# A change to a kernel

A Trainium2 kernel in Tile. Each change is traced through the code before it is run; then its result is given, and at the end why.

## The inputs

From the reference program:

~~~python
D_MODEL = 2048
BATCH = 1
SEQ = 256
DEPTH = 2
N_EVEN = (DEPTH + 1) // 2
N_ODD = DEPTH // 2
CONV_DIM = D_MODEL // 2
CONV_GROUPS = 16
CONV_WIDTH = 3
DIFF_HEADS = 8
DIFF_D = (D_MODEL // 2) // (2 * DIFF_HEADS)
DIFF_V = 2 * DIFF_D
DIFF_QK = DIFF_HEADS * 2 * DIFF_D
HYB_IN = 3 * CONV_DIM + 2 * DIFF_QK + DIFF_HEADS * DIFF_V
HYB_OUT = CONV_DIM + DIFF_HEADS * DIFF_V
FOX_HEADS = 16
FOX_D = D_MODEL // FOX_HEADS
FOX_IN = 3 * D_MODEL + FOX_HEADS
D_FF = 4 * D_MODEL
Q_BLOCK = 128
EPS = 1e-6
kernel_name = "hybrid_shortconv_diffattn_fox_sqrelu"
_drawn_inputs = setup_inputs
def setup_inputs(seed: int = 0) -> dict:
    key = jax.random.key(seed)
    ks = jax.random.split(key, 20)
    nrm = jax.random.normal
    f32 = jnp.float32
    D = D_MODEL
    return {
        "x": nrm(ks[0], (BATCH, SEQ, D), f32),
        "norm1_g": 1.0 + 0.02 * nrm(ks[1], (DEPTH, D), f32),
        "norm2_g": 1.0 + 0.02 * nrm(ks[2], (DEPTH, D), f32),
        "hyb_w_in": nrm(ks[3], (N_EVEN, D, HYB_IN), f32) * D ** -0.5,
        "hyb_conv_w": nrm(ks[4], (N_EVEN, CONV_WIDTH, CONV_DIM), f32) * CONV_WIDTH ** -0.5,
        "hyb_dq_g": 1.0 + 0.02 * nrm(ks[5], (N_EVEN, DIFF_D), f32),
        "hyb_dk_g": 1.0 + 0.02 * nrm(ks[6], (N_EVEN, DIFF_D), f32),
        "hyb_lq1": 0.1 * nrm(ks[7], (N_EVEN, DIFF_D), f32),
        "hyb_lk1": 0.1 * nrm(ks[8], (N_EVEN, DIFF_D), f32),
        "hyb_lq2": 0.1 * nrm(ks[9], (N_EVEN, DIFF_D), f32),
        "hyb_lk2": 0.1 * nrm(ks[10], (N_EVEN, DIFF_D), f32),
        "hyb_subln_g": 1.0 + 0.02 * nrm(ks[11], (N_EVEN, DIFF_V), f32),
        "hyb_w_out": nrm(ks[12], (N_EVEN, HYB_OUT, D), f32) * HYB_OUT ** -0.5,
        "fox_w_in": nrm(ks[13], (N_ODD, D, FOX_IN), f32) * D ** -0.5,
        "fox_b_f": 3.0 + 0.5 * nrm(ks[14], (N_ODD, FOX_HEADS), f32),
        "fox_q_g": 1.0 + 0.02 * nrm(ks[15], (N_ODD, FOX_D), f32),
        "fox_k_g": 1.0 + 0.02 * nrm(ks[16], (N_ODD, FOX_D), f32),
        "fox_w_out": nrm(ks[17], (N_ODD, D, D), f32) * D ** -0.5,
        "mlp_w1": nrm(ks[18], (DEPTH, D, D_FF), f32) * D ** -0.5,
        "mlp_w2": nrm(ks[19], (DEPTH, D_FF, D), f32) * D_FF ** -0.5,
    }
def setup_inputs(seed=0):
    import zlib
    import numpy as np
    out = dict(_drawn_inputs(seed))
    spreads = {}
    factors = {'norm2_g': 2.74,
     'hyb_dq_g': 5.763,
     'hyb_dk_g': 5.745,
     'hyb_lk1': 200.0,
     'hyb_lq2': 8.0,
     'hyb_lk2': 8.0,
     'hyb_subln_g': 5.418,
     'fox_q_g': 105.232,
     'fox_k_g': 105.605,
     'hyb_lq1': 64.0,
     'fox_b_f': 26.384}
    for name, (base, spread) in spreads.items():
        noise = np.random.default_rng([zlib.crc32(name.encode()), seed]).standard_normal(out[name].shape)
        drawn = base * np.exp(spread * noise) if base else spread * noise
        out[name] = __import__('jax').numpy.asarray(drawn.astype(out[name].dtype))
    for name, factor in factors.items():
        out[name] = (out[name] * factor).astype(out[name].dtype)
    return out
~~~

## The kernel

This version passes the check below.

~~~python
import math
from contextlib import ExitStack
import concourse.bass as bass
import concourse.tile as tile
from concourse import mybir
from concourse._compat import with_exitstack
F32 = mybir.dt.float32
F32R = mybir.dt.float32r
AF = mybir.ActivationFunctionType
ALU = mybir.AluOpType
AX = mybir.AxisListType
PSUM = bass.MemoryType.PSUM
DRAM = bass.MemoryType.DRAM
P = 128
D = 2048
KT = D // P
CW = 512
NCH = D // CW
EPS = 1e-6
NEG = -1e30
@with_exitstack
def trunk_kernel(
    ctx: ExitStack,
    tc: tile.TileContext,
    x, norm1_g, norm2_g, hyb_w_in, hyb_conv_w, hyb_dq_g, hyb_dk_g,
    hyb_lq1, hyb_lk1, hyb_lq2, hyb_lk2, hyb_subln_g, hyb_w_out,
    fox_w_in, fox_b_f, fox_q_g, fox_k_g, fox_w_out, mlp_w1, mlp_w2, eye,
    out,
):
    nc = tc.nc
    const = ctx.enter_context(tc.tile_pool(name="const", bufs=1))
    resid = ctx.enter_context(tc.tile_pool(name="resid", bufs=1))
    actp = ctx.enter_context(tc.tile_pool(name="actp", bufs=9))
    wraw = ctx.enter_context(tc.tile_pool(name="wraw", bufs=3))
    wspl = ctx.enter_context(tc.tile_pool(name="wspl", bufs=3))
    qkv = ctx.enter_context(tc.tile_pool(name="qkv", bufs=2))
    work = ctx.enter_context(tc.tile_pool(name="work", bufs=2))
    small = ctx.enter_context(tc.tile_pool(name="small", bufs=2))
    dram = ctx.enter_context(tc.tile_pool(name="dram", bufs=1, space=DRAM))
    accp = ctx.enter_context(tc.tile_pool(name="accp", bufs=4, space=PSUM))
    tpp = ctx.enter_context(tc.tile_pool(name="tpp", bufs=4, space=PSUM))
    xall = resid.tile([P, NCH, 2, CW], F32, name="xr")
    xr = [xall[:, n] for n in range(NCH)]
    xv = x[0].rearrange("(t p) d -> p t d", p=P)
    ident = const.tile([P, P], F32, name="ident")
    nc.scalar.dma_start(ident, eye)
    grow = work.tile([P, 2 * P], F32, name="y")[:32, :P]
    nc.sync.dma_start(grow, norm1_g.rearrange("l (k p) -> (l k) p", p=P))
    for t in range(2):
        nc.sync.dma_start(xr[0][:, t, :], xv[:, t, 0:CW])
    nc.scalar.preload_act_table_set("natural_log_exp_and_others")
    g1 = const.tile([P, 32], F32, name="g1")
    ps = tpp.tile([P, CW], F32, name="tp")
    nc.tensor.transpose(ps[:, :32], grow, ident[:32, :32])
    nc.scalar.copy(g1, ps[:, :32])
    NROW = 61
    sv = const.tile([P, NROW], F32, name="sv")
    def gcol(which, l, kt):
        c = l * KT + kt
        return g1[:, c:c + 1] if which == 0 else sv[:, c:c + 1]
    pending = []
    late = []
    def flush():
        while late:
            late.pop(0)()
    def step():
        while pending:
            try:
                next(pending[0])
                return True
            except StopIteration:
                pending.pop(0)
        return False
    def until(done):
        while not done():
            assert step()
    def rsqrt(out_t, ss, inv_n, n):
        v = small.tile([P, n], F32, name=f"rv{n}")
        nc.vector.tensor_scalar(v, ss, inv_n, EPS, ALU.mult, ALU.add)
        y = small.tile([P, n], F32, name=f"ry{n}")
        nc.scalar.activation(y, v, AF.Ln)
        nc.scalar.activation(y, y, AF.Exp, scale=-0.5)
        t = small.tile([P, n], F32, name=f"rt{n}")
        nc.vector.tensor_tensor(t, y, y, ALU.mult)
        nc.vector.scalar_tensor_tensor(t, t, -0.5, v, ALU.mult, ALU.mult)
        nc.vector.scalar_tensor_tensor(out_t, t, 1.5, y, ALU.add, ALU.mult)
    class ActT:
        def __init__(self, row):
            self.row = row
            self.left = 4
            self.both = actp.tile([P, 4, 2, 2 * P], F32R, name="act")
            self.hi = self.both[:, :, 0, :]
            self.lo = self.both[:, :, 1, :]
        def split(self, sel, src, scalar, n):
            hi, lo = self.hi[sel], self.lo[sel]
            if scalar is None:
                nc.scalar.copy(hi, src)
                nc.vector.tensor_tensor(lo, src, hi.bitcast(F32), ALU.subtract)
            else:
                nc.scalar.activation(hi, src, AF.Copy, scale=scalar)
                nc.vector.scalar_tensor_tensor(lo, src, scalar, hi.bitcast(F32), ALU.mult, ALU.subtract)
            self.left -= n
    def split_w(src, shape=(4, CW), parts=1):
        n = src.shape[1]
        wh = wspl.tile([P, *shape], F32R, name="wh")[:, :n]
        wl = wspl.tile([P, *shape], F32R, name="wl")[:, :n]
        for i in range(parts):
            s = slice(i * n // parts, (i + 1) * n // parts)
            nc.scalar.copy(wh[:, s], src[:, s])
            nc.vector.tensor_tensor(wl[:, s], src[:, s], wh[:, s].bitcast(F32), ALU.subtract)
        return wh, wl
    def gemm(acts, w, c0, first=False):
        acc = []
        total = 4 * len(acts)
        i = 0
        for ai, a in enumerate(acts):
            raw = wraw.tile([P, 4, CW], F32, name="raw")
            src = w[a.row:a.row + CW, c0:c0 + CW].rearrange("(k p) n -> p k n", p=P)
            if first and ai == 0:
                for h in range(2):
                    nc.sync.dma_start(raw[:, 2 * h:2 * h + 2, :], src[:, 2 * h:2 * h + 2, :])
            else:
                nc.sync.dma_start(raw, src)
            wh, wl = split_w(raw, parts=2 if first else 1)
            if i == 0:
                flush()
                acc += [accp.tile([P, CW], F32, name="acc") for _ in range(2)]
            until(lambda: a.left <= 0)
            for h in range(2):
                for t in range(2):
                    ts = slice(t * P, (t + 1) * P)
                    for k in (2 * h, 2 * h + 1):
                        st, sp = i + k == 0, i + k == total - 1
                        nc.tensor.matmul(acc[t], a.hi[:, k, ts], wh[:, k, :], start=st, stop=False)
                        nc.tensor.matmul(acc[t], a.hi[:, k, ts], wl[:, k, :], start=False, stop=False)
                        nc.tensor.matmul(acc[t], a.lo[:, k, ts], wh[:, k, :], start=False, stop=sp)
                step()
            i += 4
        return acc
    class Norm:
        def __init__(self, which, l):
            self.which, self.l = which, l
            self.ss = small.tile([P, 2, NCH], F32, name="nss", bufs=3)
            self.acts = [ActT(n * CW) for n in range(NCH)]
            self.rstd = None
        def chunk(self, n):
            a = self.acts[n]
            for j in range(4):
                ps = tpp.tile([P, CW], F32, name="tp")
                for t in range(2):
                    nc.tensor.transpose(ps[:, t * P:(t + 1) * P], xr[n][:, t, j * P:(j + 1) * P], ident)
                a.split((slice(None), j), ps[:, :2 * P], gcol(self.which, self.l, 4 * n + j), 1)
                if j == 1:
                    yield
            for t in range(2):
                junk = work.tile([P, CW], F32, name="junk")
                nc.scalar.activation(junk, xr[n][:, t, :], AF.Square, accum_out=self.ss[:, t, n:n + 1])
            if n == NCH - 1:
                s = small.tile([P, 2], F32, name="nsum")
                nc.vector.tensor_reduce(s, self.ss, AX.X, ALU.add)
                self.rstd = small.tile([P, 2], F32, name="rstd", bufs=3)
                rsqrt(self.rstd, s, 1.0 / D, 2)
            yield
        def finish(self):
            until(lambda: self.rstd is not None)
        def r(self, t):
            self.finish()
            return self.rstd[:, t:t + 1]
    qk_tile = []
    def proj(nm, w, c0, name, first=False):
        acc = gemm(nm.acts, w, c0, first)
        if name == "q":
            qk_tile.append(qkv.tile([P, 4, CW], F32, name="qk"))
        o = qkv.tile([P, 2, CW], F32, name="v") if name == "v" else \
            qk_tile[-1][:, (0 if name == "q" else 2):(2 if name == "q" else 4), :]
        for t in range(2):
            nc.scalar.activation(o[:, t, :], acc[t], AF.Copy, scale=nm.r(t))
        return o
    lam_init = 0.8 - 0.6 * math.exp(-0.3 * 0)
    gains = const.tile([P, 3], F32, name="gains")
    mask = const.tile([P, 3 * P], F32, name="mask")
    ones = const.tile([P, P], F32, name="ones")
    triu = const.tile([P, P], F32, name="triu")
    nlam = const.tile([P, 1], F32, name="nlam")
    bfb = const.tile([P, 16], F32, name="bfb")
    GP = 16 * 32 + 96
    gw = const.tile([P, KT, 16], F32, name="gw")
    gws = const.tile([P, GP], F32R, name="gws")
    def setup():
        rows = work.tile([P, 2 * P], F32, name="y")[:, :P]
        lv = work.tile([P, 12 * P], F32, name="ob", bufs=1)[:, :2 * P].rearrange("p (v d) -> p v d", v=4)
        nc.scalar.dma_start(rows[0:32], norm2_g.rearrange("l (k p) -> (l k) p", p=P))
        nc.scalar.dma_start(rows[32:56], hyb_conv_w[0].rearrange("w (k p) -> (w k) p", p=P))
        for c in range(0, P, 64):
            nc.scalar.dma_start(rows[56:57, c:c + 64], hyb_dq_g)
            nc.scalar.dma_start(rows[57:58, c:c + 64], hyb_dk_g)
        nc.scalar.dma_start(rows[58:59], hyb_subln_g)
        nc.scalar.dma_start(rows[59:60], fox_q_g)
        nc.scalar.dma_start(rows[60:61], fox_k_g)
        for i, v in enumerate((hyb_lq1, hyb_lk1, hyb_lq2, hyb_lk2)):
            nc.scalar.dma_start(lv[:, i, :], v.broadcast_to([P, 64]))
        nc.scalar.dma_start(bfb, fox_b_f.broadcast_to([P, 16]))
        nc.scalar.dma_start(gw, fox_w_in[0, :, 3 * D:3 * D + 16].rearrange("(k p) n -> p k n", p=P))
        nc.gpsimd.memset(mask, 0.0)
        for b in (0, 2):
            nc.gpsimd.affine_select(
                out=mask[:, b * P:(b + 1) * P], in_=mask[:, b * P:(b + 1) * P], pattern=[[-1, P]],
                compare_op=ALU.is_ge, fill=NEG, base=0, channel_multiplier=1)
        nc.gpsimd.memset(ones, 1.0)
        nc.gpsimd.affine_select(
            out=triu, in_=ones, pattern=[[1, P]], compare_op=ALU.is_ge, fill=0.0, base=0,
            channel_multiplier=-1)
        yield
        yield
        ps = tpp.tile([P, CW], F32, name="tp")
        nc.tensor.transpose(ps[:, :NROW], rows[:NROW, :], ident[:NROW, :NROW])
        nc.vector.tensor_copy(sv, ps[:, :NROW])
        nc.vector.scalar_tensor_tensor(gains[:, 0:1], sv[:, 56:57], 64.0 ** -0.5, sv[:, 57:58], ALU.mult, ALU.mult)
        nc.vector.scalar_tensor_tensor(gains[:, 1:2], sv[:, 59:60], 128.0 ** -0.5, sv[:, 60:61], ALU.mult, ALU.mult)
        nc.vector.tensor_scalar(gains[:, 2:3], sv[:, 58:59], 1.0 - lam_init, None, ALU.mult)
        yield
        lp = work.tile([P, 2, P], F32, name="y")[:, :, :64]
        nc.vector.tensor_tensor(lp, lv[:, 0::2, :], lv[:, 1::2, :], ALU.mult)
        ls = small.tile([P, 2], F32, name="ls", bufs=1)
        nc.vector.tensor_reduce(ls, lp, AX.X, ALU.add)
        nc.scalar.activation(ls, ls, AF.Exp)
        nc.vector.tensor_tensor(nlam, ls[:, 1:2], ls[:, 0:1], ALU.subtract)
        nc.vector.tensor_scalar(nlam, nlam, -lam_init, None, ALU.add)
        yield
    def head_norm(tiles, hd):
        g = CW // hd
        m = len(tiles) * 2 * g
        ss = small.tile([P, m], F32, name=f"hss{m}")
        for i, q in enumerate(tiles):
            for t in range(2):
                sq = work.tile([P, CW], F32, name="junk")
                nc.scalar.activation(sq, q[:, t, :], AF.Square)
                nc.vector.tensor_reduce(
                    ss[:, (2 * i + t) * g:(2 * i + t + 1) * g],
                    sq.rearrange("p (h d) -> p h d", d=hd), AX.X, ALU.add)
            yield
        rs = small.tile([P, m], F32, name=f"hrs{m}")
        rsqrt(rs, ss, 1.0 / hd, m)
        for i, q in enumerate(tiles):
            for t in range(2):
                v = q[:, t, :].rearrange("p (h d) -> p h d", d=hd)
                s = rs[:, (2 * i + t) * g:(2 * i + t + 1) * g]
                nc.vector.tensor_tensor(v, v, s.unsqueeze(2).broadcast_to([P, g, hd]), ALU.mult)
        yield
    def qk_transposed(q, k, h, gain):
        ps = tpp.tile([P, CW], F32, name="tp")
        hs = slice(h * P, (h + 1) * P)
        for i, s in enumerate((q, k)):
            for t in range(2):
                o = (2 * i + t) * P
                nc.tensor.transpose(ps[:, o:o + P], s[:, t, hs], ident)
        qk = work.tile([P, 2, 2 * P], F32, name="qkT")
        nc.scalar.activation(qk[:, 0, :], ps[:, :2 * P], AF.Copy, scale=gain)
        nc.vector.tensor_copy(qk[:, 1, :], ps[:, 2 * P:])
        return qk
    SEG = (slice(0, P), slice(P, 3 * P))
    def prob_transposed(p):
        ps = tpp.tile([P, CW], F32, name="tp")
        for b in range(3):
            nc.tensor.transpose(ps[:, b * P:(b + 1) * P], p[:, b * P:(b + 1) * P], ident)
        pT = work.tile([P, 3 * P], F32, name="pT")
        nc.scalar.copy(pT, ps[:, :3 * P])
        return pT
    STAGES = [("T", 0), ("S", 0), ("T", 1), ("S", 1), ("P", 0), ("T", 2), ("A", 0), ("S", 2),
              ("P", 1), ("T", 3), ("A", 1), ("S", 3), ("P", 2), ("A", 2), ("P", 3), ("A", 3)]
    def diff_attention(q, k, v, a):
        yield from head_norm((q, k), 64)
        o = work.tile([P, 12 * P], F32, name="ob", bufs=1)[:, :2 * CW].rearrange("p (t d) -> p t d", t=2)
        qk, pr, pT = {}, {}, {}
        for stage, h in STAGES:
            hs = slice(h * P, (h + 1) * P)
            if stage == "T":
                qk[h] = qk_transposed(q, k, h, gains[:, 0:1])
            elif stage == "S":
                s = work.tile([P, 2, 3 * P], F32, name="s")
                for m in range(2):
                    ms = slice(64 * m, 64 * m + 64)
                    ps = tpp.tile([P, CW], F32, name="tp")
                    nc.tensor.matmul(ps[:, 0:P], qk[h][ms, 0, 0:P], qk[h][ms, 1, 0:P], start=True, stop=True)
                    nc.tensor.matmul(
                        ps[:, P:3 * P], qk[h][ms, 0, P:2 * P], qk[h][ms, 1, :], start=True, stop=True)
                    nc.vector.tensor_tensor(s[:, m, :], ps[:, :3 * P], mask, ALU.add)
                mx = small.tile([P, 2, 2], F32, name="mx")
                rs = small.tile([P, 2, 2], F32, name="rs")
                for t in range(2):
                    nc.vector.tensor_reduce(mx[:, t, :], s[:, :, SEG[t]], AX.X, ALU.max, negate=True)
                for t in range(2):
                    for m in range(2):
                        nc.scalar.activation(
                            s[:, m, SEG[t]], s[:, m, SEG[t]], AF.Exp, bias=mx[:, t, m:m + 1],
                            accum_out=rs[:, t, m:m + 1])
                ri = small.tile([P, 2, 2], F32, name="ri")
                nc.vector.reciprocal(ri, rs)
                nc.vector.tensor_scalar(ri[:, :, 1], ri[:, :, 1], nlam, None, ALU.mult)
                for t in range(2):
                    nc.vector.tensor_scalar(s[:, 1, SEG[t]], s[:, 1, SEG[t]], ri[:, t, 1:2], None, ALU.mult)
                    nc.vector.scalar_tensor_tensor(
                        s[:, 0, SEG[t]], s[:, 0, SEG[t]], ri[:, t, 0:1], s[:, 1, SEG[t]], ALU.mult, ALU.add)
                pr[h] = s[:, 0, :]
            elif stage == "P":
                pT[h] = prob_transposed(pr[h])
            else:
                po = tpp.tile([P, CW], F32, name="tp")
                nc.tensor.matmul(po[:, 0:P], pT[h][:, 0:P], v[:, 0, hs], start=True, stop=True)
                nc.tensor.matmul(po[:, P:2 * P], pT[h][:, P:2 * P], v[:, 0, hs], start=True, stop=False)
                nc.tensor.matmul(po[:, P:2 * P], pT[h][:, 2 * P:3 * P], v[:, 1, hs], start=False, stop=True)
                nc.scalar.copy(o[:, :, hs], po[:, :2 * P].rearrange("p (t d) -> p t d", t=2))
            yield
        yield from head_norm((o,), P)
        for h in range(0, 4, 2):
            ps = tpp.tile([P, CW], F32, name="tp")
            for j in range(2):
                for t in range(2):
                    c = (2 * j + t) * P
                    nc.tensor.transpose(ps[:, c:c + P], o[:, t, (h + j) * P:(h + j + 1) * P], ident)
            a.split((slice(None), slice(h, h + 2)), ps.rearrange("p (k t) -> p k t", k=2), gains[:, 2:3], 2)
            yield
    def conv_mixer(c, u, b, half, a):
        for t in range(2):
            nc.vector.tensor_tensor(c[:, t, :], c[:, t, :], u[:, t, :], ALU.mult)
        yield
        for j in range(4):
            js = slice(j * P, (j + 1) * P)
            ps = tpp.tile([P, CW], F32, name="tp")
            for i, s in enumerate((c, b)):
                for t in range(2):
                    o = (2 * i + t) * P
                    nc.tensor.transpose(ps[:, o:o + P], s[:, t, js], ident)
            z = work.tile([P, 2 * P + 2], F32, name="z")
            nc.vector.memset(z[:, 0:2], 0.0)
            nc.scalar.copy(z[:, 2:], ps[:, :2 * P])
            def wcol(w):
                i = 32 + w * 8 + half * 4 + j
                return sv[:, i:i + 1]
            y = work.tile([P, 2 * P], F32, name="y")
            nc.vector.tensor_scalar(y, z[:, 0:2 * P], wcol(0), None, ALU.mult)
            nc.vector.scalar_tensor_tensor(y, z[:, 1:2 * P + 1], wcol(1), y, ALU.mult, ALU.add)
            nc.vector.scalar_tensor_tensor(y, z[:, 2:2 * P + 2], wcol(2), y, ALU.mult, ALU.add)
            nc.vector.tensor_tensor(y, ps[:, 2 * P:], y, ALU.mult)
            a.split((slice(None), j), y, None, 1)
            yield
    fc = const.tile([P, 2, 16], F32, name="fc")
    fcd = dram.tile([16, 2 * P], F32, name="fcd")
    def forget_gates(nm):
        wv = gws[:, :KT * 32].rearrange("p (k n) -> p k n", n=32)
        nc.scalar.copy(gws[:, KT * 32:], ones[:, :96])
        nc.scalar.copy(wv[:, :, 0:16], gw)
        nc.vector.tensor_tensor(wv[:, :, 16:32], gw, wv[:, :, 0:16].bitcast(F32), ALU.subtract)
        yield
        acc = tpp.tile([P, CW], F32, name="tp")
        for kt in range(KT):
            a = nm.acts[kt // 4]
            lw = gws[:, kt * 32:kt * 32 + P]
            nc.tensor.matmul(acc[:, :2 * P], lw, a.hi[:, kt % 4, :], start=kt == 0, stop=False)
            nc.tensor.matmul(acc[:, :2 * P], lw, a.lo[:, kt % 4, :], start=False, stop=kt == KT - 1)
            if kt % 8 == 7:
                yield
        ft = work.tile([P, 2 * P], F32, name="y")[:32, :]
        nc.vector.tensor_copy(ft, acc[:32, :2 * P])
        yield
        ps = tpp.tile([P, CW], F32, name="tp")
        for t in range(2):
            nc.tensor.transpose(ps[:, t * 32:(t + 1) * 32], ft[:, t * P:(t + 1) * P], ident[:32, :32])
        f = small.tile([P, 2, 32], F32, name="ff", bufs=1)
        nc.vector.tensor_copy(f, ps[:, :64].rearrange("p (t h) -> p t h", t=2))
        nm.finish()
        z = small.tile([P, 2, 16], F32, name="fz", bufs=1)
        nc.vector.tensor_tensor(z, f[:, :, 0:16], f[:, :, 16:32], ALU.add)
        for t in range(2):
            nc.vector.scalar_tensor_tensor(z[:, t, :], z[:, t, :], nm.r(t), bfb, ALU.mult, ALU.add)
        e = small.tile([P, 2, 16], F32, name="fe", bufs=1)
        u = small.tile([P, 2, 16], F32, name="fu", bufs=1)
        d = small.tile([P, 2, 16], F32, name="fd", bufs=1)
        nc.vector.tensor_scalar(e, z, -1.0, None, ALU.mult)
        nc.vector.tensor_tensor(e, e, z, ALU.min)
        nc.scalar.activation(e, e, AF.Exp)
        nc.vector.tensor_scalar(u, e, 1.0, None, ALU.add)
        nc.vector.scalar_tensor_tensor(d, u, -1.0, e, ALU.add, ALU.subtract)
        r = small.tile([P, 2, 16], F32, name="fr", bufs=1)
        nc.vector.reciprocal(r, u)
        nc.vector.tensor_tensor(d, d, r, ALU.mult)
        nc.scalar.activation(u, u, AF.Ln)
        nc.vector.tensor_tensor(u, u, d, ALU.subtract)
        lf = small.tile([P, 2, 16], F32, name="flf", bufs=1)
        nc.vector.scalar_tensor_tensor(lf, z, 0.0, u, ALU.min, ALU.subtract)
        yield
        yield
        yield
        ps = tpp.tile([P, CW], F32, name="tp")
        nc.tensor.matmul(ps[:, 0:16], triu, lf[:, 0, :], start=True, stop=True)
        nc.tensor.matmul(ps[:, 16:32], ones, lf[:, 0, :], start=True, stop=False)
        nc.tensor.matmul(ps[:, 16:32], triu, lf[:, 1, :], start=False, stop=True)
        nc.vector.tensor_copy(fc, ps[:, :32].rearrange("p (t h) -> p t h", t=2))
        yield
        ps = tpp.tile([P, CW], F32, name="tp")
        for t in range(2):
            nc.tensor.transpose(ps[:16, t * P:(t + 1) * P], fc[:, t, :], ident)
        ct = work.tile([P, 2 * P], F32, name="y")[:16, :]
        nc.vector.tensor_scalar(ct, ps[:16, :2 * P], -1.0, None, ALU.mult)
        nc.scalar.dma_start(fcd, ct)
        yield
    def fox_attention(q, k, v, g, a):
        bias = work.tile([P, 12 * P], F32, name="ob", bufs=1).rearrange("p (h b t) -> p h b t", h=4, b=3)
        src = fcd[4 * g:4 * g + 4, :].unsqueeze(0)
        nc.scalar.dma_start(bias[:, :, 0, :], src[:, :, 0:P].broadcast_to([P, 4, P]))
        nc.scalar.dma_start(
            bias[:, :, 1:3, :].rearrange("p h b t -> p h (b t)"), src.broadcast_to([P, 4, 2 * P]))
        tri = mask[:, 0:P].unsqueeze(1).broadcast_to([P, 4, P])
        for b in (0, 2):
            nc.gpsimd.tensor_tensor(bias[:, :, b, :], bias[:, :, b, :], tri, ALU.add)
        bv = bias.rearrange("p h b t -> p h (b t)")
        yield from head_norm((q, k), P)
        qk, pr, pT = {}, {}, {}
        for stage, h in STAGES:
            hs = slice(h * P, (h + 1) * P)
            if stage == "T":
                qk[h] = qk_transposed(q, k, h, gains[:, 1:2])
            elif stage == "S":
                ps = tpp.tile([P, CW], F32, name="tp")
                nc.tensor.matmul(ps[:, 0:P], qk[h][:, 0, 0:P], qk[h][:, 1, 0:P], start=True, stop=True)
                nc.tensor.matmul(ps[:, P:3 * P], qk[h][:, 0, P:2 * P], qk[h][:, 1, :], start=True, stop=True)
                s = work.tile([P, 2, 3 * P], F32, name="s")[:, 0, :]
                mx = small.tile([P, 2], F32, name="fmx")
                rs = small.tile([P, 2], F32, name="frs")
                for t in range(2):
                    nc.vector.scalar_tensor_tensor(
                        s[:, SEG[t]], bv[:, h, SEG[t]], fc[:, t, 4 * g + h:4 * g + h + 1], ps[:, SEG[t]],
                        ALU.add, ALU.add)
                    nc.vector.tensor_reduce(mx[:, t:t + 1], s[:, SEG[t]], AX.X, ALU.max, negate=True)
                    nc.scalar.activation(
                        s[:, SEG[t]], s[:, SEG[t]], AF.Exp, bias=mx[:, t:t + 1], accum_out=rs[:, t:t + 1])
                ri = small.tile([P, 2], F32, name="fri")
                nc.vector.reciprocal(ri, rs)
                for t in range(2):
                    nc.vector.tensor_scalar(s[:, SEG[t]], s[:, SEG[t]], ri[:, t:t + 1], None, ALU.mult)
                pr[h] = s
            elif stage == "P":
                pT[h] = prob_transposed(pr[h])
            else:
                po = tpp.tile([P, CW], F32, name="tp")
                nc.tensor.matmul(po[:, 0:2 * P], v[:, 0, hs], pT[h][:, 0:2 * P], start=True, stop=False)
                nc.tensor.matmul(po[:, P:2 * P], v[:, 1, hs], pT[h][:, 2 * P:3 * P], start=False, stop=True)
                a.split((slice(None), h), po[:, :2 * P], None, 1)
            yield
    def out_proj(acts, w, nxt):
        for part in (acts[:-1], acts[-1:]):
            for n in range(NCH):
                acc = gemm(part, w, n * CW)
                for t in range(2):
                    nc.vector.tensor_tensor(xr[n][:, t, :], acc[t], xr[n][:, t, :], ALU.add)
                if len(part) == 1:
                    pending.append(nxt.chunk(n))
    def gemm_t(acts, w, c0):
        acc = []
        for c in range(2):
            raw = wraw.tile([P, 8, 2 * P], F32, name="raw")
            r0 = c * 8 * P
            nc.sync.dma_start(raw, w[r0:r0 + 8 * P, c0:c0 + 2 * P].rearrange("(k p) n -> p k n", p=P))
            wh, wl = split_w(raw, (8, 2 * P))
            if c == 0:
                flush()
                acc += [accp.tile([P, CW], F32, name="acc") for _ in range(2)]
            for h in range(2):
                a = acts[2 * c + h]
                until(lambda: a.left <= 0)
                for f in range(2):
                    fs = slice(f * P, (f + 1) * P)
                    for k in range(4):
                        st = c + h + k == 0
                        nc.tensor.matmul(
                            acc[f], wh[:, 4 * h + k, fs], a.both[:, k, :, :].rearrange("p s t -> p (s t)"), start=st, stop=False)
                    for k in range(4):
                        sp = (c, h, k) == (1, 1, 3)
                        nc.tensor.matmul(acc[f][:, 2 * P:], wl[:, 4 * h + k, fs], a.hi[:, k, :], start=False, stop=sp)
                step()
        return acc
    KINDS = "SCSCSCCC"
    class PairS:
        def __init__(self):
            self.t = actp.tile([P, 8, 2, P], F32R, name="act")
        def fill(self, f):
            nc.vector.tensor_tensor(f[:, 4:6], f[:, 0:2], f[:, 1:4:2], ALU.subtract)
            nc.vector.tensor_tensor(f[:, 6], f[:, 5], f[:, 0], ALU.subtract)
            nc.vector.tensor_tensor(f[:, 7], f[:, 2], f[:, 6], ALU.add)
            nc.scalar.copy(self.t[:, :, 0, :], f)
            nc.vector.tensor_tensor(self.t[:, :, 1, :], f, self.t[:, :, 0, :].bitcast(F32), ALU.subtract)
        def part(self, i):
            return self.t[:, i, 0, :], self.t[:, i, 1, :]
    class PairC:
        def __init__(self, t):
            self.t = t
        def fill(self, f):
            f = f[:, :4].rearrange("p (k t) n -> p k (t n)", k=2)
            nc.scalar.copy(self.t[:, :, 0, :], f)
            nc.vector.tensor_tensor(self.t[:, :, 1, :], f, self.t[:, :, 0, :].bitcast(F32), ALU.subtract)
        def part(self, k, t):
            ts = slice(t * P, (t + 1) * P)
            return self.t[:, k, 0, ts], self.t[:, k, 1, ts]
    def hidden(nm, w, c0):
        pairs, half = [], None
        for i, kind in enumerate(KINDS):
            acc = gemm_t(nm.acts, w, c0 + 2 * i * P)
            if kind == "S":
                p = PairS()
            elif half is not None:
                p, half = PairC(half), None
            elif "C" in KINDS[i + 1:]:
                t = actp.tile([P, 4, 2, 2 * P], F32R, name="act")
                p, half = PairC(t[:, :2]), t[:, 2:]
            else:
                p = PairC(qkv.tile([P, 2, 2, 2 * P], F32R, name="v"))
            pairs.append(p)
            def take(acc=acc, p=p):
                f = qkv.tile([P, 4, CW], F32, name="qk")[:, :2].rearrange("p a (f n) -> p (a f) n", n=P)
                for j in range(2):
                    fj = f[:, 2 * j:2 * j + 2].rearrange("p t n -> p (t n)")
                    nc.scalar.copy(fj, acc[j][:, 2 * P:])
                    nc.vector.tensor_tensor(fj, acc[j][:, :2 * P], fj, ALU.add)
                f4 = f[:, :4].rearrange("p t n -> p (t n)")
                nc.vector.scalar_tensor_tensor(f4, f4, 0.0, f4, ALU.max, ALU.mult)
                p.fill(f)
            late.append(take)
        return pairs
    def products(acc, a, b, started, last):
        nc.tensor.matmul(acc, a[0], b[0], start=not started, stop=False)
        nc.tensor.matmul(acc, a[0], b[1], start=False, stop=False)
        nc.tensor.matmul(acc, a[1], b[0], start=False, stop=last)
    def gemm_pair(pairs, w, r0, n, r2, done):
        B = {}
        live = set()
        for i, (kind, p) in enumerate(zip(KINDS, pairs)):
            raw = wraw.tile([P, 4, CW], F32, name="raw")
            nc.sync.dma_start(
                raw.rearrange("p (k h) n -> p k (h n)", k=2),
                w[r0 + 2 * i * P:r0 + 2 * (i + 1) * P, n * CW:(n + 2) * CW].rearrange("(k p) n -> p k n", p=P))
            more = KINDS[i + 1:]
            if kind == "S":
                T = qkv.tile([P, 4, CW], F32, name="qk")
                nc.vector.tensor_tensor(
                    T[:, 0:2], raw[:, 1:3], raw[:, 0:1].broadcast_to([P, 2, CW]), ALU.add)
                nc.vector.tensor_tensor(T[:, 2], T[:, 1], raw[:, 1], ALU.add)
                nc.vector.tensor_tensor(T[:, 3], T[:, 2], raw[:, 3], ALU.add)
                wa, wb = split_w(raw[:, 1:4]), split_w(T)
            else:
                wa = split_w(raw)
            if i == 0:
                flush()
                for nm in ("P2", "Q3", "Q4", "X"):
                    B[nm] = accp.tile([P, CW], F32, name="acc")
                for nm in ("P1", "Q5", "P7", "P6"):
                    B[nm] = tpp.tile([P, CW], F32, name="tp")
            def mul(bank, a, ws, j, last):
                products(B[bank], a, (ws[0][:, j, :], ws[1][:, j, :]), bank in live, last)
                live.add(bank)
            if kind == "S":
                for bank, f, ws, j in (
                        ("P1", 0, wa, 0), ("P2", 2, wa, 2), ("Q3", 7, wa, 1),
                        ("Q5", 5, wb, 0), ("P7", 4, wb, 1), ("P6", 6, wb, 2), ("Q4", 3, wb, 3)):
                    mul(bank, p.part(f), ws, j, "S" not in more and bank in ("P1", "Q5", "P7", "P6"))
            else:
                for k in range(2):
                    for bank, t, h in (("P2", 0, 1), ("Q3", 0, 0), ("X", 1, 0), ("Q4", 1, 1)):
                        mul(bank, p.part(k, t), wa, 2 * k + h, not more and k == 1)
            if i == KINDS.rindex("S") + 1:
                E = qkv.tile([P, 4, CW], F32, name="qk")
                nc.scalar.copy(E[:, 3], B["P1"])
                nc.vector.tensor_tensor(E[:, 2], B["P6"], E[:, 3], ALU.add)
                nc.vector.tensor_tensor(E[:, 1], B["P7"], E[:, 2], ALU.add)
                nc.vector.tensor_tensor(
                    E[:, 0:3:2], B["Q5"].unsqueeze(1).broadcast_to([P, 2, CW]), E[:, 1:3], ALU.subtract)
                for t in (1, 0):
                    x2 = xall[:, n:n + 2, t, :]
                    e = E[:, 2 - 2 * t:4 - 2 * t]
                    nc.vector.scalar_tensor_tensor(x2, e, r2[:, t:t + 1], x2, ALU.mult, ALU.add)
                done(0)
            step()
        def final():
            for bank, m, t in (("P2", n + 1, 0), ("Q3", n, 0), ("X", n, 1), ("Q4", n + 1, 1)):
                nc.vector.scalar_tensor_tensor(
                    xr[m][:, t, :], B[bank], r2[:, t:t + 1], xr[m][:, t, :], ALU.mult, ALU.add)
                done(1, m, t)
        late.append(final)
    def mlp(nm, l, nxt):
        ov = out[0].rearrange("(t p) d -> p t d", p=P)
        r2 = None
        for g in range(4):
            pairs = hidden(nm, mlp_w1[l], g * D)
            if g == 0:
                r2 = small.tile([P, 2], F32, name="r2", bufs=3)
                for t in range(2):
                    nc.vector.tensor_tensor(r2[:, t:t + 1], nm.r(t), nm.r(t), ALU.mult)
            for n in (0, 2):
                def done(stage, m=None, t=None, n=n, g=g):
                    if g != 3:
                        return
                    if nxt is None:
                        if stage == 1:
                            q = nc.sync if t == 0 else nc.scalar
                            q.dma_start(ov[:, t, m * CW:(m + 1) * CW], xr[m][:, t, :])
                    elif n == 2 and stage == 0:
                        pending.extend([nxt.chunk(0), nxt.chunk(1)])
                    elif n == 2 and (m, t) == (n + 1, 1):
                        pending.extend([nxt.chunk(2), nxt.chunk(3)])
                gemm_pair(pairs, mlp_w2[l], g * D, n, r2, done)
        if nxt is None:
            flush()
    def load_x(n):
        if n > 0:
            nc.sync.dma_start(xr[n], xv[:, :, n * CW:(n + 1) * CW])
        yield from nm.chunk(n)
    nm = Norm(0, 0)
    pending += [load_x(n) for n in range(NCH)] + [setup()]
    w = hyb_w_in[0]
    C = 1024
    acts = []
    for g in range(2):
        q = proj(nm, w, 3 * C + g * CW, "q", first=g == 0)
        k = proj(nm, w, 4 * C + g * CW, "k")
        v = proj(nm, w, 5 * C + g * CW, "v")
        acts.append(ActT(C + g * CW))
        pending.append(diff_attention(q, k, v, acts[-1]))
    for g in range(2):
        c = proj(nm, w, C + g * CW, "q")
        u = proj(nm, w, 2 * C + g * CW, "k")
        b = proj(nm, w, g * CW, "v")
        acts.append(ActT(g * CW))
        pending.append(conv_mixer(c, u, b, g, acts[-1]))
    nm2 = Norm(1, 0)
    out_proj(acts, hyb_w_out[0], nm2)
    nm = Norm(0, 1)
    mlp(nm2, 0, nm)
    w = fox_w_in[0]
    acts = []
    for g in range(4):
        q = proj(nm, w, g * CW, "q")
        if g == 0:
            pending.append(forget_gates(nm))
        k = proj(nm, w, D + g * CW, "k")
        v = proj(nm, w, 2 * D + g * CW, "v")
        acts.append(ActT(g * CW))
        pending.append(fox_attention(q, k, v, g, acts[-1]))
    nm2 = Norm(1, 1)
    out_proj(acts, fox_w_out[0], nm2)
    mlp(nm2, 1, None)
_INS = ["x", "norm1_g", "norm2_g", "hyb_w_in", "hyb_conv_w", "hyb_dq_g", "hyb_dk_g",
        "hyb_lq1", "hyb_lk1", "hyb_lq2", "hyb_lk2", "hyb_subln_g", "hyb_w_out",
        "fox_w_in", "fox_b_f", "fox_q_g", "fox_k_g", "fox_w_out", "mlp_w1", "mlp_w2"]
_OUTS = [((1, 256, 2048), "float32")]
def kernel(**inputs):
    import numpy as _np
    import concourse.bacc as _bacc
    import concourse.tile as _tile
    from concourse import mybir as _mybir
    from concourse.bass_utils import run_bass_kernel_spmd as _run
    nc = _bacc.Bacc("TRN2", target_bir_lowering=False, num_devices=1, dynamic_dma_scratch_size=1024)
    arrays, args = {}, []
    for name in _INS:
        a = _np.ascontiguousarray(inputs[name])
        arrays[f"in_{name}_dram"] = a
        args.append(nc.dram_tensor(f"in_{name}_dram", a.shape, _mybir.dt.from_np(a.dtype), kind="ExternalInput").ap())
    arrays["eye_dram"] = _np.eye(P, dtype=_np.float32)
    args.append(nc.dram_tensor("eye_dram", (P, P), _mybir.dt.float32, kind="ExternalInput").ap())
    for i, (shape, dtype) in enumerate(_OUTS):
        dt = _mybir.dt.from_np(_np.dtype(dtype))
        args.append(nc.dram_tensor(f"out_{i}_dram", shape, dt, kind="ExternalOutput").ap())
    with _tile.TileContext(nc) as tc:
        trunk_kernel(tc, *args)
    r = _run(nc, [arrays], core_ids=[0])
    got = tuple(r.results[0][f"out_{i}_dram"] for i in range(len(_OUTS)))
    return got[0]
~~~

## The check

Each version is built for the chip and then run in the instruction-level simulator with its race detector on. The run must end, and the outputs must be finite and agree with the reference within bounds. A version can fail by a data race, a semaphore race, a deadlock, NaN or inf, wrong values, a read of memory that it has not written, or a refusal by the build. The simulator fills memory that was never written with NaN and refuses most reads of bytes that still belong to an earlier tile. Tile gives a tile its slot at its first write; tiles of one tag take their slots in the order in which the code first writes them, while other ready work may be reordered; a deadlock over slots is found when the kernel is built. The race detector takes semaphore waits and drains, with what follows from them, as order. Queue order serves between TensorE's matmuls and transposes, except in the row-tile case below; on another engine it does not order a compute instruction's write after an earlier compute instruction's read, whatever the distance. It also counts as data races, when nothing orders them, two engines on one PSUM bank and 32-partition quadrant, reads included; two matmuls from different row tiles of one tiling mode into one bank and quadrant; and two Pool instructions in which different Q7 cores both read or both write the same 16 partitions, the cores being counted from each operand's start partition. A wait on an engine's compute instruction covers its earlier compute instructions. Most reads of SBUF or PSUM bytes last written under another tensor's name are refused, padding included.

## Change 1, to the kernel above

~~~diff
--- before.py
+++ after.py
@@ -184,8 +184,6 @@
     nlam = const.tile([P, 1], F32, name="nlam")
     bfb = const.tile([P, 16], F32, name="bfb")
     GP = 16 * 32 + 96
-    gw = const.tile([P, KT, 16], F32, name="gw")
-    gws = const.tile([P, GP], F32R, name="gws")
     def setup():
         rows = work.tile([P, 2 * P], F32, name="y")[:, :P]
         lv = work.tile([P, 12 * P], F32, name="ob", bufs=1)[:, :2 * P].rearrange("p (v d) -> p v d", v=4)
@@ -200,7 +198,6 @@
         for i, v in enumerate((hyb_lq1, hyb_lk1, hyb_lq2, hyb_lk2)):
             nc.scalar.dma_start(lv[:, i, :], v.broadcast_to([P, 64]))
         nc.scalar.dma_start(bfb, fox_b_f.broadcast_to([P, 16]))
-        nc.scalar.dma_start(gw, fox_w_in[0, :, 3 * D:3 * D + 16].rearrange("(k p) n -> p k n", p=P))
         nc.gpsimd.memset(mask, 0.0)
         for b in (0, 2):
             nc.gpsimd.affine_select(
@@ -347,6 +344,11 @@
     fc = const.tile([P, 2, 16], F32, name="fc")
     fcd = dram.tile([16, 2 * P], F32, name="fcd")
     def forget_gates(nm):
+        gt = actp.tile([P, 16 * P], F32R, name="act")
+        gws = gt[:, :GP]
+        gw = gt[:, 8 * P:10 * P].bitcast(F32).rearrange("p (k n) -> p k n", n=16)
+        nc.scalar.dma_start(gw, fox_w_in[0, :, 3 * D:3 * D + 16].rearrange("(k p) n -> p k n", p=P))
+        yield
         wv = gws[:, :KT * 32].rearrange("p (k n) -> p k n", n=32)
         nc.scalar.copy(gws[:, KT * 32:], ones[:, :96])
         nc.scalar.copy(wv[:, :, 0:16], gw)
@@ -479,7 +481,7 @@
                         nc.tensor.matmul(acc[f][:, 2 * P:], wl[:, 4 * h + k, fs], a.hi[:, k, :], start=False, stop=sp)
                 step()
         return acc
-    KINDS = "SCSCSCCC"
+    KINDS = "SCSDSCSC"
     class PairS:
         def __init__(self):
             self.t = actp.tile([P, 8, 2, P], F32R, name="act")
@@ -509,7 +511,7 @@
                 p = PairS()
             elif half is not None:
                 p, half = PairC(half), None
-            elif "C" in KINDS[i + 1:]:
+            elif set("CD") & set(KINDS[i + 1:]):
                 t = actp.tile([P, 4, 2, 2 * P], F32R, name="act")
                 p, half = PairC(t[:, :2]), t[:, 2:]
             else:
@@ -533,11 +535,23 @@
     def gemm_pair(pairs, w, r0, n, r2, done):
         B = {}
         live = set()
+        def load(i):
+            raw = wraw.tile([P, 4, CW], F32, name="raw")
+            src = w[r0 + 2 * i * P:r0 + 2 * (i + 1) * P, n * CW:(n + 2) * CW].rearrange("(k p) n -> p k n", p=P)
+            nc.sync.dma_start(raw.rearrange("p (k h) n -> p k (h n)", k=2), src)
+            if KINDS[i] != "D":
+                return raw, None
+            wl = wspl.tile([P, 4, CW], F32R, name="wl")
+            nc.scalar.activation(wl, raw, AF.Copy, scale=-1.0)
+            for k in range(2):
+                nc.gpsimd.dma_start(
+                    wl.rearrange("p (k h) n -> p k (h n)", k=2)[:, k], src[:, k], accum_op=ALU.add)
+            return raw, wl
+        ahead = {}
         for i, (kind, p) in enumerate(zip(KINDS, pairs)):
-            raw = wraw.tile([P, 4, CW], F32, name="raw")
-            nc.sync.dma_start(
-                raw.rearrange("p (k h) n -> p k (h n)", k=2),
-                w[r0 + 2 * i * P:r0 + 2 * (i + 1) * P, n * CW:(n + 2) * CW].rearrange("(k p) n -> p k n", p=P))
+            raw, wl = ahead.pop(i, None) or load(i)
+            if KINDS[i + 1:i + 2] == "D":
+                ahead[i + 1] = load(i + 1)
             more = KINDS[i + 1:]
             if kind == "S":
                 T = qkv.tile([P, 4, CW], F32, name="qk")
@@ -546,6 +560,9 @@
                 nc.vector.tensor_tensor(T[:, 2], T[:, 1], raw[:, 1], ALU.add)
                 nc.vector.tensor_tensor(T[:, 3], T[:, 2], raw[:, 3], ALU.add)
                 wa, wb = split_w(raw[:, 1:4]), split_w(T)
+            elif kind == "D":
+                wa = wspl.tile([P, 4, CW], F32R, name="wh"), wl
+                nc.scalar.copy(wa[0], raw)
             else:
                 wa = split_w(raw)
             if i == 0:
@@ -562,6 +579,13 @@
                         ("P1", 0, wa, 0), ("P2", 2, wa, 2), ("Q3", 7, wa, 1),
                         ("Q5", 5, wb, 0), ("P7", 4, wb, 1), ("P6", 6, wb, 2), ("Q4", 3, wb, 3)):
                     mul(bank, p.part(f), ws, j, "S" not in more and bank in ("P1", "Q5", "P7", "P6"))
+            elif kind == "D":
+                for q in (0, 2, 1):
+                    for k in range(2):
+                        for bank, t, h in (("P2", 0, 1), ("Q3", 0, 0), ("X", 1, 0), ("Q4", 1, 1)):
+                            nc.tensor.matmul(
+                                B[bank], p.part(k, t)[q // 2], wa[q % 2][:, 2 * k + h, :], start=bank not in live, stop=False)
+                            live.add(bank)
             else:
                 for k in range(2):
                     for bank, t, h in (("P2", 0, 1), ("Q3", 0, 0), ("X", 1, 0), ("Q4", 1, 1)):
@@ -657,7 +681,7 @@
     import concourse.tile as _tile
     from concourse import mybir as _mybir
     from concourse.bass_utils import run_bass_kernel_spmd as _run
-    nc = _bacc.Bacc("TRN2", target_bir_lowering=False, num_devices=1, dynamic_dma_scratch_size=1024)
+    nc = _bacc.Bacc("TRN2", target_bir_lowering=False, num_devices=1, dynamic_dma_scratch_size=4096)
     arrays, args = {}, []
     for name in _INS:
         a = _np.ascontiguousarray(inputs[name])
~~~

### Trace

**Step 1. The hunks, in order.**
- `gw` (16·16·4 = 1024 B) and `gws` (608·4 = 2432 B) leave pool `const`.
- The `gw` load leaves `setup()`.
- `forget_gates` takes one "act" tile `gt`, puts both views in it, loads `gw`, and has one more `yield`.
- `KINDS` goes from "SCSCSCCC" to "SCSDSCSC". This decides which tiles `hidden` takes from tags "act" and "v".
- The allocation test in `hidden` accepts "C" or "D".
- `gemm_pair` gets `load(i)`, with a "wl" tile filled by ACT and by two accumulating Pool DMAs for D, and loads D one trip early.
- The D branch takes a "wh" tile and copies `raw` into it.
- D matmuls go to banks P2, Q3, X, Q4 in another order.
- `dynamic_dma_scratch_size` goes from 1024 to 4096.

**Step 2. Space.** The scratch grows by 3072 B per partition, and `const` shrinks by 1024 + 2432 = 3456 B. The net is 384 B less. No other pool has its `bufs` or largest tile shape changed: `gt` is 2048 four-byte elements, as is `[P, 4, 2, 2 * P]`. The sum does not grow.

**Step 3. The gate tile.** Is every byte written before it is read? `gws = gt[:, :GP]` covers columns 0 to 607. `gw` covers 1024 to 1279, so the views are disjoint. `wv` covers 0 to 511, its halves written by the ACT copy and the DVE subtract. Columns 512 to 607 are written by `nc.scalar.copy(gws[:, KT * 32:], ones[:, :96])`. The last weight slice, kt = 15, is 480 to 607. All reads fall on written columns of `gt`. The DMA into `gw` is float32 to float32 after the bitcast, so no cast falls on the ACT queue. During this stretch at most four norm tiles, `gt` and four attention tiles are live, which is at most nine; `gt` has its last reader within `forget_gates`, before `nm2` writes its tiles in `out_proj`. Nothing fails here.

**Step 4. The D load.** Is the accumulate legal and ordered? ACT writes `wl` as −hi (scale −1.0, rounded to F32R). Two `nc.gpsimd.dma_start(..., accum_op=ALU.add)` then add the weights, giving w − hi. The Trainium skill's DMA page ties per-element accumulate and cast to the GpSimd path, and this is the queue used. It also warns that an accumulate beside another access of the same bytes loses writes; here the two DMAs write `[:, 0]` and `[:, 1]`, disjoint halves. Their order after the ACT write and before the matmuls comes from Tile's access tracking of the one tile `wl`. Whether the rounding to F32R precedes the addition is not stated by the Trainium skill; it would touch only low-order bits of one product.

**Step 5. "wl" and "raw" slots around D.** Each has 3 slots. Trip 0 (S) takes two "wl", trip 1 (C) one. Trip 2 runs `load(2)`, then `load(3)`, whose `wl` needs a slot from trip 0; its readers are trip 0's matmuls, already issued. Trip 2's two `split_w` calls then take the slots of trip 0's second tile and of trip 1's tile, also with all readers issued. Trip 3 takes no new "wl". Trip 4 needs two while the D tile and trip 2's two are outstanding, all with readers issued before trip 4. "raw" at `load(3)` holds raw 1 and 2 and replaces raw 0. The suspicion of a cycle in these tags is closed by that order.

**Step 6. D matmuls and the banks.** The q loop (0, 2, 1) gives hi·hi, lo·hi, hi·lo: `part[0]·wa[0]`, `part[1]·wa[0]`, `part[0]·wa[1]`. These are the three products of `products`. Trip 3 comes after P2, Q3, X and Q4 went live at trips 0 and 1, so `start` is False. The last stop is on trip 7, kind C. `KINDS.rindex("S") + 1` is now 7, so E is formed at trip 7, after P1, Q5, P7 and P6 stopped at trip 6. That still lies within the loop.

**Step 7. The "act" tag in `hidden`.** How many tiles are live at once against `bufs=9`? The four `nm.acts` tiles are read by `gemm_t(nm.acts, ...)` in every group g = 0..3, so none is released before g = 3.

With the old string "SCSCSCCC" the pairs take: i=0 S, i=1 C (new tile), i=2 S, i=3 C (its half), i=4 S, i=5 C (new tile), i=6 C (its half), i=7 C (falls to `qkv`, tag "v"). That is 3 + 2 = 5 "act" tiles, and 4 + 5 = 9, exactly the pool.

With "SCSDSCSC":
- i=0: `PairS`, act 5 in all.
- i=1: C, half None, more C/D follow, new tile, 6.
- i=2: `PairS`, 7.
- i=3: D, takes the half.
- i=4: `PairS`, 8.
- i=5: C, half None again, `KINDS[6:]` = "SC" holds a C, new tile, 9.
- i=6: `PairS`, 10.
- i=7: C takes the half.

The count is 4 + 6 = 10 against nine slots. The `else` branch with tag "v" is no longer reached.

**Step 8. Can the tenth tile obtain a slot?** It is first written by `nc.scalar.copy(self.t[:, :, 0, :], f)` in `fill`, run by `flush()` at i=7 of g = 0. A slot must come from one of nine tiles.
- The norm tiles are still to be read by `gemm_t` in g = 1, 2, 3.
- The five pair tiles are read by `gemm_pair` for n = 0 and again for n = 2, so the earliest release follows n = 2, trip 0 or so.

Could the scheduler bring n = 2 forward? `gemm_pair` for n = 2 takes four "acc" and four "tp" banks, and all eight are held by n = 0: P2, Q3, X, Q4 until `final`, which reads them after trip 7. Trip 6 of n = 0 reads `p.part(f)` of the very tile without a slot, and feeds the same banks. So the tile waits for n = 2, n = 2 waits for n = 0's banks, and n = 0 waits for the tile. The norm tiles lead to the same loop, since g = 1's pairs come later still.

Earlier holders do not matter: `out_proj`'s attention tiles are finished with by then, and counting them could only raise the total. No reordering breaks the cycle.

**Step 9. Weighing.** Steps 2 to 6 left no certain fault; the unresolved one is the cast order in the accumulate, a matter of values reached only in a run. The slot shortage of steps 7 and 8 holds on every schedule and arises in group 0 of the first `mlp`, while the kernel is being built. It is expected to be met first: the build should report a deadlock over the "act" slots.

Verdict before the run: it deadlocks (chance of passing: 3 in 100).

### Result

The version deadlocked.

~~~text
DeadlockException: Deadlock detected!
Tile act_3599 (needed by I-3615, InstTensorCopy from kernel.py::492) is waiting for a slot of tag 'act' (without tag= or offset=, a tile's tag is its name) of pool 'actp' (bufs=9); all of that tag's slots are held by act_2300, act_2301, act_2302, act_2303, act_3069, act_3159, act_3246, act_3422, act_3512.
Tile wh_3983 (needed by I-3985, InstTensorCopy from kernel.py::109) is waiting for a slot of tag 'wh' (without tag= or offset=, a tile's tag is its name) of pool 'wspl' (bufs=3); all of that tag's slots are held by wh_3911, wh_3915, wh_3942.
Tile raw_4056 (needed by I-4057, InstDMACopy from kernel.py::541) is waiting for a slot of tag 'raw' (without tag= or offset=, a tile's tag is its name) of pool 'wraw' (bufs=3); all of that tag's slots are held by raw_3977, raw_4024, raw_4054.
If the tiles on a line above must be live at the same time, raise bufs= for their tag or give some of them another tag.
  line 695, in kernel: with _tile.TileContext(nc) as tc:
~~~

## Trying a fix

Steps 7 and 8 found this: act_3599 is pair 6's `PairS`; act_2300 to act_2303 are the norm tiles, act_3069 to act_3512 pairs 0, 1, 2, 4, 5. One slot must be saved. `bufs=10` adds 8192 B; pairs 5 and 7 fit the two idle "v" slots.

~~~diff
--- before.py
+++ after.py
@@ -512,5 +512,5 @@
             elif half is not None:
                 p, half = PairC(half), None
-            elif set("CD") & set(KINDS[i + 1:]):
+            elif "D" in KINDS[i + 1:]:
                 t = actp.tile([P, 4, 2, 2 * P], F32R, name="act")
                 p, half = PairC(t[:, :2]), t[:, 2:]
~~~

Only pair 1 now opens a shared "act" tile, and pair 3 takes its half: 4 norm + 4 `PairS` + 1 = 9. Pairs 5 and 7 each take a 4096 B "v" tile, the tag's two slots, so space is unchanged. Their last reads precede the next group's fills. The deadlock should go. What remains is the accumulating DMA into F32R, its rounding and order, and the values with a fourth S pair, none of them yet run. Chance of passing: 77 in 100.

The patched version was refused by the build.

~~~text
DOES NOT COMPILE: [INTERNAL_ERROR] [NCC_INLA001] Unhandled exception with message: === BIR verification failed ===
Reason: Instruction output is consumed by FP32r matmult I-8359 but is not rounded to FP32r
Instruction: I-8324
Opcode: DMACopy
Instruction Source: (DMACopy: I-8324)Source Kernel "kernel:"File "kernel.py",line 350
Output index: 0
Argument AP:
Access Pattern: [[2048,128],[16,16],[1,16]]
Offset: 1024
Memory Location: {act_8323}@SB<0,73472>(128x8192)#Internal DebugInfo: <act_8323||[128, 2048]>
[cut]
~~~

### A second try, on top of the first

The first deadlock is gone: the build now reaches BIR verification, where a second fault shows that it had hidden. I-8324 is the DMACopy of kernel.py line 350, the `gw` load. Its pattern is 128 partitions of 16 × 16 float32 at offset 1024 = 8·P of act_8323, which is `gt`. FP32r matmul I-8359 consumes that memory location through `gws`. It reads at most columns 0 to 607, so the refusal evidently goes by location and not by bytes: step 3's disjoint views do not help. The cut part is not needed. `gw` needs unrounded float32 storage that no FP32r matmul reads; a rounding load would lose the low half. Tag "y" offers 2·P = 256 = 16·16 float32 elements, exactly its size, while `const` would cost 1024 B. The accumulating loads write `wl` as F32R.

~~~diff
--- before.py
+++ after.py
@@ -347,5 +347,5 @@
         gt = actp.tile([P, 16 * P], F32R, name="act")
         gws = gt[:, :GP]
-        gw = gt[:, 8 * P:10 * P].bitcast(F32).rearrange("p (k n) -> p k n", n=16)
+        gw = work.tile([P, 2 * P], F32, name="y").rearrange("p (k n) -> p k n", n=16)
         nc.scalar.dma_start(gw, fox_w_in[0, :, 3 * D:3 * D + 16].rearrange("(k p) n -> p k n", p=P))
         yield
~~~

`gt` then receives only F32R outputs, and `gw` keeps full float32 in a 1024 B "y" slot, so space does not grow. Tag "y" has two slots; `gw` is last read by the subtract before `ft` and `ct` are written, so no cycle arises. The earlier `wl` DMAs carry lower positions in the program and were not the ones named, a mild sign that they verify. The simulator's treatment of accumulate into F32R, and the values, remain untested. Chance of passing: 77 in 100.

The patched version passed the check.

The run confirms that "act" fits nine slots and that the build accepts `gw` in a float32 tile; the patched version was not run on a chip. Both faults are cured, each hunk's need shown by its refusal. The D loads, the fourth S pair and `gt` stay. Given up: `gw` no longer rides in `gt` but takes a "y" slot, and pairs 5 and 7 of the next group share two "v" slots with this one's. `const` could also hold `gw` if its 1024 B fit there, which was not run. The first try listed what remained without the `gw` load, which was the next thing refused.

## Why change 1 failed

The first fault is one of slots: a tag shares its `bufs` slots among all its tiles that are live together. The rule shows in the code and in the message. The old string kept within it because its last C fell to tag "v".

The second fault lay behind it. The build's verifier refuses a tile that an FP32r matmul consumes if an instruction such as the `gw` load writes it without rounding to FP32r. The refusal named the whole tile, although the matmuls' columns and those of `gw` are disjoint, and `.bitcast(F32)` makes the load a plain float32 write. Before the change `gw` and `gws` were separate `const` tiles, and `gws` was written only by engine instructions with F32R output.

The trace in hindsight. The recount in step 7, "The count is 4 + 6 = 10 against nine slots", and step 8, which found that no holder can be freed first, decided the result and hold. Step 3's "Nothing fails here" is false: it asked whether bytes are written before they are read and whether the views overlap, and took the bitcast as settling the dtype. The build refused exactly that load once the deadlock was gone. So step 9's "Steps 2 to 6 left no certain fault" is false too. Step 5 counted "wl" and "raw" but left out "wh", a tag that the message lists among the waits, likely as a consequence. The doubt in step 4 over rounding in the accumulating DMA did not matter to the check: the patched version keeps that load, and its values were within bounds. Step 4 puts the reach of that doubt too low, though: if the weights were rounded to F32R as `wa[0]` is before the addition, the sum with −hi would be zero, and the whole product with `wa[1]` would be lost, not only its low-order bits.

To carry over. When a change alters a string or list that decides which pool tag each tile takes, recount by hand the tiles of each tag that must be live together, long-lived ones included, against `bufs`, above all when the old count filled the pool exactly. When a change puts two views into one tile, check each writer's dtype against what the tile's matmuls demand, even where the views share no byte.
